# A change to a kernel

A Trainium2 kernel in raw Bass. Each change is traced through the code before it is run; then its result is given, and at the end why.

## The inputs

From the reference program:

~~~python
D_MODEL = 1024
BATCH = 1
SEQ = 256
DEPTH = 1
D_MIX = D_MODEL
D_POOL = D_MIX // 2
POOL_WINDOWS = (2, 4, 8, 16)
N_POOL_GROUPS = len(POOL_WINDOWS)
POOL_GROUP = D_POOL // N_POOL_GROUPS
D_ATTN = D_MIX - D_POOL
HEAD_DIM = 64
N_HEADS = D_ATTN // HEAD_DIM
DILATED_PATTERNS = ((128, 1), (512, 4), (2048, 16))
Q_BLOCK = 128
N_EXPERTS = 32
TOP_K = 4
D_EXPERT = D_MODEL
SWIGLU_LIMIT = 7.0
SWIGLU_ALPHA = 1.702
EPS = 1e-5
NEG_INF = -1e30
kernel_name = 'hybrid_pool_dilated_attn_moe'
_drawn_inputs = setup_inputs
def setup_inputs(seed: int = 0) -> dict:
    key = jax.random.key(seed)
    ks = jax.random.split(key, 14)
    f32 = jnp.float32
    d_in = D_POOL + 3 * D_ATTN
    nrm = lambda k, shape, scale: jax.random.normal(k, shape, f32) * scale
    return {
        'x': nrm(ks[0], (BATCH, SEQ, D_MODEL), 1.0),
        'g_mix': 1.0 + nrm(ks[1], (DEPTH, D_MODEL), 0.02),
        'w_in': nrm(ks[2], (DEPTH, D_MODEL, d_in), D_MODEL ** -0.5),
        'w_pool': nrm(ks[3], (DEPTH, N_POOL_GROUPS, POOL_GROUP, POOL_GROUP), POOL_GROUP ** -0.5),
        'pool_scale': 1.0 + nrm(ks[4], (DEPTH, D_POOL), 0.02),
        'w_out': nrm(ks[5], (DEPTH, D_MIX, D_MODEL), D_MIX ** -0.5),
        'g_ffn': 1.0 + nrm(ks[6], (DEPTH, D_MODEL), 0.02),
        'w_router': nrm(ks[7], (DEPTH, D_MODEL, N_EXPERTS), D_MODEL ** -0.5),
        'b_router': nrm(ks[8], (DEPTH, N_EXPERTS), 0.01),
        'w_gu': nrm(ks[9], (DEPTH, N_EXPERTS, D_MODEL, 2 * D_EXPERT), D_MODEL ** -0.5),
        'b_gu': nrm(ks[10], (DEPTH, N_EXPERTS, 2 * D_EXPERT), 0.01),
        'w_down': nrm(ks[11], (DEPTH, N_EXPERTS, D_EXPERT, D_MODEL), D_EXPERT ** -0.5),
        'b_down': nrm(ks[12], (DEPTH, N_EXPERTS, D_MODEL), 0.01),
        'g_final': 1.0 + nrm(ks[13], (D_MODEL,), 0.02),
    }
def setup_inputs(seed=0):
    import zlib
    import numpy as np
    out = dict(_drawn_inputs(seed))
    spreads = {}
    factors = {'b_gu': 8.0, 'b_down': 8.0, 'g_final': 2.745}
    for name, (base, spread) in spreads.items():
        noise = np.random.default_rng([zlib.crc32(name.encode()), seed]).standard_normal(out[name].shape)
        drawn = base * np.exp(spread * noise) if base else spread * noise
        out[name] = __import__('jax').numpy.asarray(drawn.astype(out[name].dtype))
    for name, factor in factors.items():
        out[name] = (out[name] * factor).astype(out[name].dtype)
    return out
~~~

## The kernel

This version passes the check below. Parts that the changes do not touch are left out, as marked.

~~~python
from contextlib import ExitStack
import concourse.bass as bass
import numpy as np
from concourse import mybir
F32 = mybir.dt.float32
F32R = mybir.dt.float32r
I32 = mybir.dt.int32
U32 = mybir.dt.uint32
ALU = mybir.AluOpType
ACT = mybir.ActivationFunctionType
AX = mybir.AxisListType
P = 128
T, D = 256, 1024
TT = T // P
DC = D // P
DP = 512
DA = 512
# ... lines 18 to 25 left out
N_IN = DP + 3 * DA
# ... lines 27 to 29 left out
GU_U, DN_U = 4, 2
# ... lines 31 to 37 left out
for _name, _w in (("ident", P), ("earlier", P), ("ones", P), ("slots", SLOTS), ("experts", E),
# ... lines 39 to 42 left out
def constants():
# ... lines 44 to 48 left out
    put("ident", np.eye(P))
# ... lines 50 to 62 left out
def hybrid_layer(nc, x, g_mix, w_in, w_pool, pool_scale, w_out, g_ffn, w_router, b_router,
                 w_gu, b_gu, w_down, b_down, g_final, consts, out):
    KB = 1024
    with ExitStack() as ctx:
# ... lines 67 to 71 left out
        def at(name, shape, dt, off):
            size = 4
            for s in shape[1:]:
                size *= s
            assert off + size <= arena_bytes, (name, off, size)
            return nc.alloc_sbuf_tensor_at(name, shape, dt, offset=base + off)
# ... lines 78 to 80 left out
        acc = at("acc", [P, TT, D], F32, 160 * KB)
# ... lines 82 to 94 left out
        h2 = at("h2", [P, TT, D], F32, 184 * KB)
        disp = at("disp", [P, TT, 2, SLOTS], F32, 192 * KB + 256)
        gated = at("gated", [P, TT, 2, 2, SLOTS], F32, 193 * KB + 256)
        gfin = at("gfin", [P, D], F32, 48 * KB)
        outs = at("outs", [P, TT, D], F32, 52 * KB)
        junk3 = [at(f"junk3{t}", [P, D], F32, (184 + 4 * t) * KB) for t in range(TT)]
# ... lines 101 to 113 stand in the diff
        diag = at("diag", [P, TT, P], F32, 184 * KB)
        vecs = at("vecs", [2 * DC + 4, P], F32, 196 * KB + 256)
        mixh = [at("mixh0", [P, DC // 2, T], F32R, 168 * KB), at("mixh1", [P, DC // 2, T], F32R, 176 * KB)]
        mixl = [at("mixl0", [P, DC // 2, T], F32R, 172 * KB), at("mixl1", [P, DC // 2, T], F32R, 180 * KB)]
        pooled = at("pooled", [P, 4, T], F32, 64 * KB)
        wpool = at("wpool", [P, 4, P], F32, 68 * KB)
# ... lines 120 to 129 left out
        junk2 = [at(f"junk2{t}", [P, D], F32, (192 * KB + 256, 188 * KB)[t]) for t in range(TT)]
# ... lines 131 to 133 left out
        top = [0]
        def small(name, shape, dt=F32):
# ... lines 136 to 138 left out
            top[0] += (size + 31) // 32 * 32
            return at(name, shape, dt, top[0] - (size + 31) // 32 * 32)
        top[0] = 197 * KB + 4 * TT * H * (HD + 1)
# ... lines 142 to 156 left out
        top[0] = 197 * KB
# ... lines 158 to 175 left out
        assert top[0] <= 197 * KB + 4 * TT * H * (HD + 1)
        ps = ctx.enter_context(nc.psum_tensor("ps", [P, 8, 512], F32))
        GU = (0, 2)
        Y = (4, 5)
        M = (6, 7)
        ATT = (6, 7, 4, 5)
        def c_(name, rows=P):
            lo, hi = _AT[name]
            return cst[0:rows, lo:hi]
# ... lines 185 to 187 left out
        half_used = sem("half_used")
# ... lines 189 to 195 left out
        down_loaded = [[sem(f"down_loaded{h}{u}") for u in range(DN_U)] for h in range(2)]
# ... lines 197 to 203 left out
        wout_high, wout_low, half_projected = sem("wout_high"), sem("wout_low"), sem("half_projected")
# ... lines 205 to 208 left out
        squares, inv_ready, rstd_ready, scaled = sem("squares"), sem("inv_ready"), sem("rstd_ready"), sem("scaled")
# ... lines 210 to 212 left out
        win_high, win_low, ymix_dve = (
            [sem(f"win_high{h}") for h in range(2)], [sem(f"win_low{h}") for h in range(2)], sem("ymix_dve"))
        diag_ready, rsb_turned, rsb_ready = sem("diag_ready"), sem("rsb_turned"), sem("rsb_ready")
        q_summed, u_summed, k_summed = sem("q_summed"), sem("u_summed"), sem("k_summed")
# ... lines 217 to 224 left out
        half_added, wrt_scaled = sem("half_added"), sem("wrt_scaled")
        projected, h2_turned, h2T_act, h2T_dve, logits = (
            sem("projected"), sem("h2_turned"), sem("h2T_act"), sem("h2T_dve"), sem("logits"))
# ... lines 228 to 237 left out
        first_disp, disp_ready, gated_ready, gathered, xT_ready = (
            sem("first_disp"), sem("disp_ready"), sem("gated_ready"), sem("gathered"), sem("xT_ready"))
        pair_copied, disp_turned, dispT_ready = sem("pair_copied"), sem("disp_turned"), sem("dispT_ready")
        scattered, added, pair_taken = sem("scattered"), sem("added"), sem("pair_taken")
# ... lines 242 to 257 left out
        def _(sp):
            sp.dma_start(cst[:, 0:P], consts[:, 0:P]).then_inc(ident_loaded, 16)
            def load_x(b):
                cols = slice(b * 2 * P, (b + 1) * 2 * P)
                sp.dma_start(acc[:, :, cols], x[0, :, cols].rearrange("(t p) n -> p t n", p=P)).then_inc(x_loaded[b], 16)
            load_x(0)
            sp.dma_start(win[0][0][:, 0:DA], w_in[0, 0:P, DP:DP + DA]).then_inc(q_loaded, 16)
            sp.dma_start(win[0][0][:, DA:HALF], w_in[0, 0:P, DP + DA:DP + 2 * DA]).then_inc(win_loaded[0][0], 16)
            for h in range(2):
                for c in range(1 - h, DC):
                    if h == 0:
                        sp.dma_start(win[0][c][:, :], w_in[0, c * P:(c + 1) * P, DP:DP + 2 * DA]).then_inc(
# ... lines 270 to 274 left out
                    if h == 0 and c < DC // 2:
                        load_x(c)
                    if h == 0 and c == 5:
                        sp.dma_start(cst[:, P:N_CONST], consts[:, P:N_CONST]).then_inc(const_loaded, 16)
            sp.dma_start(wrt[:], w_router[0].rearrange("(c p) e -> p c e", p=P)).then_inc(router_loaded, 16)
# ... lines 280 to 288 stand in the diff
                sp.dma_start(dst, src).then_inc(gu_loaded[half][u], 16)
            def load_gu_piece(e, k, s, loaded):
                src = w_gu[0, bass.ds(e, 1), 4 * (k // 2) * P:4 * (k // 2 + 1) * P, :].rearrange("a (p r) n -> p (a r) n", r=4)
                sp.dma_start(raw[:, s], src[:, 2 * (k % 2):2 * (k % 2) + 2, :]).then_inc(loaded[k], 16)
            def load_halves(e, s):
# ... lines 294 to 298 left out
            def load_down(e, u, s, loaded):
                src = w_down[0, bass.ds(e, 1), :, :].rearrange("a (p r) n -> p (a r) n", r=8)
                sp.dma_start(raw[:, s].rearrange("p b (r n) -> p (b r) n", r=2),
                             src[:, 4 * u:4 * u + 4, :]).then_inc(loaded[u], 16)
            def load_pieces(e, u, s):
                src = w_down[0, bass.ds(e, 1), :, :].rearrange("a (p r) n -> p (a r) n", r=8)
                for v in range(2):
                    sp.dma_start(raw[:, s, v, :].rearrange("p (r n) -> p r n", r=2),
# ... lines 307 to 319 stand in the diff
            load_gu_piece(1, 0, 4, second_loaded)
# ... lines 321 to 329 stand in the diff
            triples = sp.snap(sp.value_load(further[0:1, 0:1], min_val=0, max_val=MORE) + 4)
            def free(i, k):
                before = PRE_U + k - RAW
                sp.wait_ge(unit_used, i * ITER_U + (before if isinstance(i, int) and i == 0 and before < 4 else before + 1))
            def iteration(j, third, last=False, small=None, small_next=None):
# ... lines 335 to 350 left out
                def down(e, u, k, loaded):
                    free(i, k)
                    load_down(e, u, at_(k), loaded)
                k = GU_U
                if j is not None:
                    down(a, 1, k + 1, down_loaded[0])
# ... lines 357 to 364 left out
                else:
                    for u in range(DN_U):
                        down(a + 1, u, k + u, down_loaded[1])
                if not last:
                    gate_up(nxt + 1, ITER_U, 1, small_next)
                    down(nxt, 0, ITER_U + GU_U, down_loaded[0])
# ... lines 371 to 383 left out
            sp.dma_start(gfin[:], g_final.rearrange("(a n) -> a n", a=1).broadcast_to([P, D])).then_inc(gfin_loaded, 16)
# ... lines 385 to 391 left out
        def _(pool):
# ... lines 393 to 407 left out
            for g, w in enumerate(WINDOWS):
                ins = pool.tensor_tensor(pooled[:, g, 0:PAD], window_sums(g)[:, PAD:2 * PAD],
                                         c_("invcount")[:, g * PAD:(g + 1) * PAD], ALU.mult)
# ... lines 411 to 419 left out
        def _(act):
# ... lines 421 to 424 left out
            act.activation(scrap[:, 0:1], c_("ident")[:, 0:1], ACT.Sqrt)
            def win_part(h, c):
                act.wait_ge(win_loaded[h][c], 16)
                act.activation(winh[h][c][:, :], win[h][c][:, :], ACT.Copy).then_inc(win_high[h], 1)
            def turned_high(b):
                act.wait_ge(x_turned, b + 1)
                for c in (2 * b, 2 * b + 1):
                    ins = act.activation(hTh[:, c, :], ps[:, b, (c % 2) * T:(c % 2 + 1) * T], ACT.Copy,
# ... lines 433 to 437 left out
            act.activation(winh[0][0][:, 0:DA], win[0][0][:, 0:DA], ACT.Copy).then_inc(win_high[0], 1)
            act.wait_ge(win_loaded[0][0], 16)
            act.activation(winh[0][0][:, DA:HALF], win[0][0][:, DA:HALF], ACT.Copy).then_inc(win_high[0], 1)
# ... lines 441 to 450 left out
            for t in range(TT):
                act.activation(junk[t][:], acc[:, t, :], ACT.Square, accum_out=ssq[:, t:t + 1]).then_inc(squares, 1)
# ... lines 453 to 458 left out
            act.activation(scrap[:, 1:2], c_("ident")[:, 0:1], ACT.Exp)
            act.wait_ge(q_summed, 1)
            act.activation(qT[:].rearrange("p c t -> p (c t)"), ps[:, 6:8, :].rearrange("p a b -> p (a b)"),
                           ACT.Copy).then_inc(q_ready, 1)
            for c in range(6, DC):
                win_part(1, c)
# ... lines 465 to 471 stand in the diff
            def exps(tile, sm):
                act.wait_ge(max_ready, tile + 1)
                for s in range(H):
                    ins = act.activation(sm[:, s, :], sm[:, s, :], ACT.Exp, bias=nmx[:, tile, s:s + 1],
                                         accum_out=den[:, tile, s:s + 1])
# ... lines 477 to 479 left out
            def copy_probs(n):
                act.wait_ge(probs_turned, n + 1)
                act.activation(prT_of(n), turned_probs(n), ACT.Copy).then_inc(prT_act, 1)
            copy_probs(0)
            copy_probs(2)
# ... lines 485 to 487 left out
            act.activation(vau[:, 1], ps[:, 3, :].rearrange("p (h d) -> p h d", h=H), ACT.Copy,
                           scale=rs[:, 1:2]).then_inc(v_ready, 1)
            copy_probs(4)
            for j in range(4):
                act.wait_ge(attended, j + 1)
                act.activation(mixh[1][:, j, :], ps[:, ATT[j], 0:T],
                               ACT.Copy).then_inc(ymix_ready, 1)
            act.wait_ge(ypool_done, 1)
            for g in range(4):
                ins = act.activation(mixh[0][:, g, :], ps[:, 4 + g // 2, (g % 2) * T:(g % 2 + 1) * T], ACT.Copy,
                                     scale=vecT[:, DC + g:DC + g + 1])
                if g % 2:
                    ins.then_inc(ypool_high, 1)
            act.activation(scrap[:, 2:3], c_("ident")[:, 0:1], ACT.Sqrt)
            def root(t):
# ... lines 503 to 510 stand in the diff
                act.activation(h2T[:, c:c + n, t * P:(t + 1) * P], ps[:, bank, 0:n * P].rearrange("p (c t) -> p c t", c=n),
                               ACT.Copy).then_inc(h2T_act, 1)
# ... lines 513 to 526 stand in the diff
                act.activation(e4[:, t, :], v8[:, t, 0:K], ACT.Exp, bias=nv1[:, t:t + 1],
                               accum_out=s4[:, t:t + 1]).then_inc(exp4_done, 1)
            act.activation(scrap[:, 4:5], c_("ident")[:, 0:1], ACT.Sigmoid)
            def gu_copy(e, half, used):
                act.wait_ge(unit_used, used)
                if not (isinstance(e, int) and e == 0):
                    act.wait_ge(gu_turned, e)
                act.activation(gu[:].rearrange("p (r q) -> p r q", r=8),
                               ps[:, GU[half]:GU[half] + 2, :].rearrange("p a b -> p (a b)").rearrange(
                                   "p (q r) -> p r q", r=8), ACT.Copy).then_inc(gu_copied, 1)
# ... lines 537 to 539 left out
            def y_copy(i, half, used):
# ... lines 541 to 543 left out
                act.activation(ysc[:, half, :], ps[:, Y[half], :], ACT.Copy).then_inc(outputs_ready, 1)
# ... lines 545 to 551 left out
            def iteration(i, last):
# ... lines 553 to 559 left out
                else:
                    act.activation(scrap[:, 5:6], c_("ones")[:, 0:1], ACT.Sqrt)
                    act.wait_ge(unit_used, used(i, ITER_U - GU_U))
                    act.activation(ysc[0:SLOTS, 1, :], ps[0:SLOTS, Y[1], :], ACT.Copy).then_inc(outputs_ready, 1)
# ... lines 564 to 567 left out
            for t in range(TT):
                act.wait_ge(added, last_pair * 4 + 2 + TT + 2 * t)
                act.activation(junk3[t][:], acc[:, t, :], ACT.Square, accum_out=ssq[:, t:t + 1]).then_inc(squares, 1)
# ... lines 571 to 575 left out
            act.activation(outs[:, 0, 0:512], outs[:, 0, 0:512], ACT.Copy, scale=rs[:, 0:1]).then_inc(out_ready[0], 1)
        @block.vector
        def _(dve):
# ... lines 579 to 586 left out
            def win_rest(h, c):
                dve.wait_ge(win_high[h], c + 2 - h)
                dve.tensor_tensor(winl[h][c][:, :], win[h][c][:, :], winh[h][c][:, :].bitcast(F32),
                                  ALU.subtract).then_inc(win_low[h], 1)
# ... lines 591 to 598 left out
            for n, cols in enumerate((slice(0, DA), slice(DA, HALF))):
                dve.wait_ge(win_high[0], n + 1)
                dve.tensor_tensor(winl[0][0][:, cols], win[0][0][:, cols], winh[0][0][:, cols].bitcast(F32),
                                  ALU.subtract).then_inc(win_low[0], 1)
# ... lines 603 to 610 left out
            dve.wait_ge(squares, 2)
            link(dve.tensor_scalar(inv[:], ssq[:], 1.0 / D, EPS, ALU.mult, ALU.add))
# ... lines 613 to 617 left out
            for t in range(TT):
                ins = dve.tensor_scalar(diag[:, t, :], c_("ident"), rs[:, t:t + 1], None, ALU.mult)
# ... lines 620 to 626 left out
                return dve.tensor_tensor(out_, ps[:, bank:bank + 2, :].rearrange("p a (b t) -> p (a b) t", b=2),
                                         bc(rsb[:].rearrange("p (a t) -> p a t", a=1), P, 4, T), ALU.mult)
            dve.wait_ge(rsb_ready, 1)
            dve.wait_ge(k_summed, 1)
            by_rstd(kT[:], 4).then_inc(k_ready, 1)
            for c in range(5, DC):
# ... lines 633 to 639 stand in the diff
                dve.scalar_tensor_tensor(
                    out=sm[:], in0=ps[:, bank:bank + H * keys // 512, :].rearrange("p a (b k) -> p (a b) k", k=keys),
                    scalar=rsq[:, 1 - n:2 - n], in1=bc(c_(lncount).rearrange("p (a k) -> p a k", a=1), P, H, keys),
                    op0=ALU.mult, op1=ALU.add).then_inc(masked, 1)
                dve.wait_ge(masked, n + 1)
# ... lines 645 to 652 left out
            def copy_probs(n):
                dve.wait_ge(probs_turned, n + 1)
                dve.tensor_copy(prT_of(n), turned_probs(n)).then_inc(prT_dve, 1)
            mask_and_max(0, sm1, 4, "lncount1", 2 * P)
            mask_and_max(1, sm0, 4, "lncount0", P)
            wout_rest(4)
            wout_rest(5)
# ... lines 660 to 671 stand in the diff
            copy_probs(5)
            for j in range(4):
                dve.wait_ge(ymix_ready, j + 1)
                dve.tensor_tensor(mixl[1][:, j, :], ps[:, ATT[j], 0:T],
                                  mixh[1][:, j, :].bitcast(F32), ALU.subtract).then_inc(ymix_dve, 1)
            dve.wait_ge(windows_summed, 1)
            for g, w in enumerate(WINDOWS):
# ... lines 679 to 686 stand in the diff
                    out=mixl[0][:, g, :], in0=ps[:, 4 + g // 2, (g % 2) * T:(g % 2 + 1) * T],
                    scalar=vecT[:, DC + g:DC + g + 1],
                    in1=mixh[0][:, g, :].bitcast(F32), op0=ALU.mult, op1=ALU.subtract)
            ins.then_inc(ypool_ready, 1)
            def add_mixer(t, lo, hi, count):
                dve.wait_ge(projected, count)
                return dve.tensor_tensor(acc[:, t, lo * 512:hi * 512],
                                         ps[:, 2 * t + lo:2 * t + hi, :].rearrange("p a b -> p (a b)"),
                                         acc[:, t, lo * 512:hi * 512], ALU.add)
            def copy_turned(count, t, c, n, bank):
                dve.wait_ge(h2_turned, count)
                dve.tensor_copy(h2T[:, c:c + n, t * P:(t + 1) * P],
                                ps[:, bank, 0:n * P].rearrange("p (c t) -> p c t", c=n)).then_inc(h2T_dve, 1)
            def inverse_tile(t, count):
                dve.wait_ge(squares, count + 1)
                link(dve.tensor_scalar(inv[:, t:t + 1], ssq[:, t:t + 1], 1.0 / D, EPS, ALU.mult, ALU.add))
                dve.reciprocal(inv[:, t:t + 1], inv[:, t:t + 1]).then_inc(inv_ready, 1)
            def top(t):
                dve.wait_ge(logits, t + 1)
                dve.wait_ge(rstd_ready, t + 2)
                link(dve.scalar_tensor_tensor(out=lg[:, t, :], in0=ps[:, t, 0:E], scalar=rs[:, t:t + 1],
                                              in1=brt[:], op0=ALU.mult, op1=ALU.add))
                link(dve.max(v8[:, t, :], lg[:, t, :]))
                link(dve.max_index(i8[:, t, :], v8[:, t, :], lg[:, t, :]))
                link(dve.tensor_tensor(onehot[:, t], bc(c_("experts").rearrange("p (a e) -> p a e", a=1), P, K, E),
                                       bc(i8[:, t, 0:K].rearrange("p (k a) -> p k a", a=1), P, K, E), ALU.is_equal))
                dve.tensor_reduce(mask[:, t, :], onehot[:, t].rearrange("p k e -> p e k"), AX.X,
                                  ALU.add).then_inc(mask_ready, 1)
            def first_slots(t, counts):
# ... lines 716 to 719 left out
                return dve.tensor_tensor(disp[:, t, :, :],
                                         bc(c_("slots").rearrange("p (a s) -> p a s", a=1), P, 2, SLOTS),
                                         bc(rank[:, t, 0:2].rearrange("p (a b) -> p a b", b=1), P, 2, SLOTS), ALU.is_equal)
            def gather_copy(job, count):
                dve.wait_ge(gathered, count)
                dve.tensor_tensor(xT[:, 4 * job:4 * job + 4].rearrange("p c e s -> p c (e s)"),
                                  ps[:, M[job], :].rearrange("p (c s) -> p c s", c=4),
                                  bc(gT[:, 4 * job:4 * job + 4].rearrange("p (c a) -> p c a", a=1), P, 4, P),
                                  ALU.mult).then_inc(xT_ready, 1)
            dve.wait_ge(router_loaded, 32)
            dve.wait_ge(gT_loaded, 16)
            for c in range(DC):
# ... lines 732 to 748 stand in the diff
            top(1)
            dve.tensor_scalar(nv1[:], v8[:, :, 0], -1.0, None, ALU.mult).then_inc(top_ready, 1)
            first_slots(1, ps[:, 3, 0:E]).then_inc(disp_ready, 1)
            dve.wait_ge(exp4_done, 2)
            link(dve.reciprocal(r4[:], s4[:]))
# ... lines 754 to 758 left out
            link(dve.scalar_tensor_tensor(out=over[:], in0=c_("limits"), scalar=most[:, 0:1], in1=c_("triples"),
# ... lines 760 to 773 left out
            def build_gated(count):
                dve.wait_ge(pair_copied, count)
                for t in range(TT):
                    for a in range(2):
                        ins = dve.tensor_scalar(gated[:, t, a, :, :],
                                                bc(c_("slots").rearrange("p (a s) -> p a s", a=1), P, 2, SLOTS),
                                                rpair[:, t, a:a + 1], cpair[:, t, a:a + 1], ALU.is_equal, ALU.mult)
                ins.then_inc(gated_ready, 1)
            def build_disp(e):
                for t in range(TT):
                    mine = rank[:, t, bass.ds(e, 2)].rearrange("p (a b) -> p a b", b=1)
                    ins = dve.tensor_tensor(disp[:, t, :, :],
                                            bc(c_("slots").rearrange("p (a s) -> p a s", a=1), P, 2, SLOTS),
# ... lines 787 to 806 left out
            turned = ps[:, M[0]:M[0] + 2, :].rearrange("p a (m s) -> p (a m) s", s=SLOTS)
# ... lines 808 to 820 left out
            def add_scattered(i, job):
                dve.wait_ge(scattered, i * 4 - 4 + (job + 1))
                part = acc[:, job // 2, (job % 2) * 512:(job % 2 + 1) * 512]
                dve.tensor_tensor(part, ps[:, M[job % 2], :], part, ALU.add).then_inc(added, 1)
            dve.wait_ge(biasT_ready, 4)
            clip(0, 0)
            def iteration(i, last):
                swiglu(i * 2, 0)
                if not isinstance(i, int):
                    for job in range(4):
                        add_scattered(i, job)
                dve.wait_ge(disp_turned, i + 1)
                dve.tensor_copy(dispT[:].rearrange("p a t q -> p (a t q)"), ps[:, M[0], :]).then_inc(dispT_ready, 1)
# ... lines 834 to 854 left out
            for job in range(4):
                dve.wait_ge(scattered, last_pair * 4 + (job + 1))
                part = acc[:, job // 2, (job % 2) * 512:(job % 2 + 1) * 512]
                dve.tensor_tensor(part, ps[:, job, :], part, ALU.add).then_inc(added, 1)
            def weigh(t, h):
                cols = slice(h * 512, (h + 1) * 512)
                return dve.scalar_tensor_tensor(out=outs[:, t, cols], in0=acc[:, t, cols], scalar=rs[:, t:t + 1],
                                                in1=gfin[:, cols], op0=ALU.mult, op1=ALU.mult)
            inverse_tile(0, 2 * TT + 1)
            dve.wait_ge(gfin_loaded, 16)
            dve.wait_ge(added, last_pair * 4 + 4 + TT)
            dve.tensor_tensor(outs[:, 0, 0:512], acc[:, 0, 0:512], gfin[:, 0:512], ALU.mult).then_inc(out_weighted, 1)
# ... lines 867 to 873 left out
        def _(pe):
            def mm(out_, lhsT, rhs, start=True, stop=True, shared=False):
                return pe.matmul(out_, lhsT, rhs, start=start, stop=stop, skip_group_check=shared)
            pe.wait_ge(ident_loaded, 16)
            def turn_x(b):
                pe.wait_ge(x_loaded[b], 16)
                for c in (2 * b, 2 * b + 1):
                    for t in range(TT):
                        ins = pe.transpose(ps[:, b, (c % 2) * T + t * P:(c % 2) * T + (t + 1) * P],
                                           acc[:, t, c * P:(c + 1) * P], c_("ident"))
                ins.then_inc(x_turned, 1)
            for _ in range(3):
                mm(ps[:, 4, 0:P], c_("ident"), c_("ident"))
            turn_x(0)
            pe.wait_ge(vec_loaded, 48)
            pe.transpose(ps[:, 7, 0:2 * DC + 4], vecs[:], c_("ident", 2 * DC + 4)[:, 0:2 * DC + 4]).then_inc(vec_turned, 1)
            def by_channel(c, bank, h, column):
                last = c == DC - 1
                for j in range(4):
                    o = ps[:, bank + j // 2, (j % 2) * T:(j % 2 + 1) * T]
                    cols = slice(column + j * P, column + (j + 1) * P)
                    first = c == 0
                    mm(o, winh[h][c][:, cols], hTh[:, c, :], start=first and j % 2 == 0, stop=False, shared=True)
                    mm(o, winh[h][c][:, cols], hTl[:, c, :], start=False, stop=False, shared=True)
                    ins = mm(o, winl[h][c][:, cols], hTh[:, c, :], start=False, stop=last, shared=True)
                return ins
            def first_chunk(parts):
                for product, (w, x_) in enumerate(((winh, hTh), (winh, hTl), (winl, hTh))):
                    if product == 1:
                        pe.wait_ge(hTl_ready, 1)
                    for n, (bank, column) in enumerate(parts):
                        if product != 1:
                            pe.wait_ge((win_low if product else win_high)[0], n + 1)
                        for j in range(4):
                            mm(ps[:, bank + j // 2, (j % 2) * T:(j % 2 + 1) * T],
                               w[0][0][:, column + j * P:column + (j + 1) * P], x_[:, 0, :],
                               start=product == 0 and j % 2 == 0, stop=False, shared=True)
            def by_token(c, h, column):
                first, last = c == 0, c == DC - 1
                for t in range(TT):
                    o, cols, tok = ps[:, 2 + t, :], slice(column, column + DA), slice(t * P, (t + 1) * P)
                    mm(o, hTh[:, c, tok], winh[h][c][:, cols], start=first, stop=False)
                    mm(o, hTh[:, c, tok], winl[h][c][:, cols], start=False, stop=False)
                    ins = mm(o, hTl[:, c, tok], winh[h][c][:, cols], start=False, stop=last)
                return ins
            for _ in range(5):
                mm(ps[:, 5, 0:P], c_("ident"), c_("ident"))
# ... lines 921 to 924 left out
            for c in range(1, DC):
# ... lines 926 to 928 left out
                pe.wait_ge(win_low[0], c + 2)
                q = by_channel(c, 6, 0, 0)
                k = by_channel(c, 4, 0, DA)
                if c == 6:
                    pe.wait_ge(const_loaded, 16)
                    pe.wait_ge(diag_ready, 1)
                    for t in range(TT):
                        ins = mm(ps[:, 2, t * P:(t + 1) * P], c_("ones"), diag[:, t, :])
# ... lines 937 to 939 left out
            def score(n, bank, keys):
                tile = 1 - n
                for h in range(H):
# ... lines 943 to 945 left out
                    ins = mm(ps[:, bank + s // per, (s % per) * keys:(s % per + 1) * keys],
# ... lines 947 to 949 left out
            for c in range(4):
                pe.wait_ge(win_low[1], c + 1)
                by_channel(c, 0, 1, 0)
                v = by_token(c, 1, DP)
# ... lines 954 to 957 left out
                if c == 1:
                    pe.wait_ge(masked, 1)
                    score(1, 4, P)
            v.then_inc(half_used, 1)
            def project(t, n, chunks):
# ... lines 963 to 986 stand in the diff
            pe.wait_ge(prT_act, 1)
            turn_probs(4)
            pe.wait_ge(prT_dve, 1)
            turn_probs(5)
            def attend(j, kb):
                for a in range(2):
                    rows, s = slice(a * HD, (a + 1) * HD), 4 * a + j
                    ins = mm(ps[rows, ATT[j], kb * P:T], vau[:, kb, 2 * j + a, :],
# ... lines 995 to 1004 left out
            for j in range(2):
                attend(j, 0).then_inc(attended, 1)
            for j in range(2, 4):
                attend(j, 1)
                attend(j, 0).then_inc(attended, 1)
# ... lines 1010 to 1016 stand in the diff
                    for g in range(4):
                        ins = mm(ps[:, 4 + g // 2, (g % 2) * T:(g % 2 + 1) * T], wpool[:, g, :], pooled[:, g, :])
                    ins.then_inc(ypool_done, 1)
                pe.wait_ge(wout_low, c - 3)
                for t in range(TT):
                    for n in range(2):
# ... lines 1023 to 1032 stand in the diff
                return ins
            def route(t, chunks):
# ... lines 1035 to 1085 stand in the diff
                        ins = mm(ps[:, M[job], (c % 4) * P:(c % 4 + 1) * P],
                                 h2[:, t, c * P:(c + 1) * P],
                                 disp[:, t, :, :], start=t == 0, stop=t == TT - 1)
                ins.then_inc(gathered, 1)
            def gu_unit(half, c, s, count, pieces=None):
                r = c % 2
# ... lines 1092 to 1098 left out
                for b in range(2):
                    for h in range(2):
                        col = h * FE + b * 512
                        weights = early[:, r, col:col + 512] if s is None else raw[:, s, r, col:col + 512]
                        ins = mm(ps[h * SLOTS:(h + 1) * SLOTS, GU[half] + b, :], xT[:, c, half, :],
# ... lines 1104 to 1107 left out
            def down_unit(half, u, s, count, last=False):
                if not last:
                    pe.wait_ge(down_loaded[half][u], count * 16)
                for r in range(4):
# ... lines 1112 to 1114 left out
                    for h in range(2):
                        col = r % 2 * D + h * 512
                        ins = mm(ps[h * SLOTS:(h + 1) * SLOTS, Y[half], :], actT[:, half, m, :],
                                 raw[:, s, r // 2, col:col + 512], start=m == 0, stop=m == DC - 1)
                ins.then_inc(unit_used, 1)
            def turn_gu(e):
                pe.wait_ge(gu_copied, e + 1)
                for m in range(DC):
                    ins = pe.transpose(ps[:, M[m // 4], (m % 4) * P:(m % 4 + 1) * P],
                                       gu[:, m * P:(m + 1) * P], c_("ident"))
                ins.then_inc(gu_turned, 1)
            def scatter(t, biases):
                for h in range(2):
                    rows = slice(h * SLOTS, (h + 1) * SLOTS)
                    if biases:
                        mm(ps[:, M[h], :], combT[rows, t, :], bdown[rows, :], stop=False)
                    for a in range(2):
                        ins = mm(ps[:, M[h], :], dispT[rows, a, t, :], ysc[rows, a, :],
# ... lines 1133 to 1144 left out
            for t in range(TT):
                ins = pe.transpose(ps[:, 4, t * P:(t + 1) * P], comb2[:, t, :], c_("ident"))
# ... lines 1147 to 1151 left out
            def iteration(j, third, last, first=False, biases=False, pieces=None):
                i = number(j, third)
                for k in range(DC):
# ... lines 1155 to 1165 left out
                    if k == 2 and not first:
                        pe.wait_ge(added, i * 4 - 4 + (TT + 2))
                        scatter(1, biases)
                    if k == 3:
                        if not first:
                            pe.wait_ge(added, i * 4 - 4 + (TT + 3))
                        pe.wait_ge(gated_ready, i + 1)
                        for a in range(2):
                            for t in range(TT):
                                ins = pe.transpose(ps[:, M[0], (2 * a + t) * P:(2 * a + t + 1) * P],
                                                   gated[:, t, a, :, :].rearrange("p c s -> p (c s)"), c_("ident"))
# ... lines 1177 to 1179 left out
                if not last:
# ... lines 1181 to 1183 left out
                    if not first:
                        pe.wait_ge(added, i * 4 - 4 + (TT + 4))
# ... lines 1186 to 1189 left out
                else:
                    pe.wait_ge(dispT_ready, i + 1)
                    pe.wait_ge(added, i * 4 - 4 + (TT + 4))
# ... lines 1193 to 1211 left out
            def last_scatter(a, t):
                for h in range(2):
                    rows = slice(h * SLOTS, (h + 1) * SLOTS)
                    ins = mm(ps[:, 2 * t + h, :], dispT[rows, a, t, :], ysc[rows, a, :], start=a == 0, stop=a == 1)
# ... lines 1216 to 1230 left out
_INS = ["x", "g_mix", "w_in", "w_pool", "pool_scale", "w_out", "g_ffn", "w_router", "b_router",
        "w_gu", "b_gu", "w_down", "b_down", "g_final"]
def kernel(**inputs):
# ... lines 1234 to 1241 left out
    args.append(nc.dram_tensor("out", (1, T, D), F32, kind="ExternalOutput").ap())
# ... lines 1243 to 1245 left out
~~~

## The check

Each version is built for the chip and then run in the instruction-level simulator with its race detector on. The run must end, and the outputs must be finite and agree with the reference within bounds. A version can fail by a data race, a semaphore race, a deadlock, NaN or inf, wrong values, a read of memory that it has not written, or a refusal by the build. The simulator fills memory that was never written with NaN and refuses most reads of bytes that still belong to an earlier tile.

## Change 1, to the kernel above

~~~diff
--- before.py
+++ after.py
@@ -101,13 +101,14 @@
         def win_at(h, c, high):
             if h == 0:
                 return (64 + 32 * high + 4 * c) * KB
-            return (((16, 32), (0, 48))[c // 4][high] + 4 * (c % 4)) * KB
+            return ((16 + 16 * high + 4 * c) if c < 4 else ((0, 48)[c // 6] + 8 * high + 4 * (c % 2))) * KB
         win = [[at(f"win{h}{c}", [P, HALF], F32, win_at(h, c, 0)) for c in range(DC)] for h in range(2)]
         winl = [[at(f"winl{h}{c}", [P, HALF], F32R, win_at(h, c, 0)) for c in range(DC)] for h in range(2)]
         winh = [[at(f"winh{h}{c}", [P, HALF], F32R, win_at(h, c, 1)) for c in range(DC)] for h in range(2)]
-        wout = at("wout", [P, DC, D], F32, 128 * KB)
-        woutl = at("woutl", [P, DC, D], F32R, 128 * KB)
-        wouth = at("wouth", [P, DC, D], F32R, 96 * KB)
+        WOUT_HIGH, WOUT_LOW = (128, 96, 112, 120), (136, 104, 144, 152)
+        wout = [at(f"wout{b}", [P, 2, D], F32, WOUT_LOW[b] * KB) for b in range(DC // 2)]
+        woutl = [at(f"woutl{c}", [P, D], F32R, (WOUT_LOW[c // 2] + 4 * (c % 2)) * KB) for c in range(DC)]
+        wouth = [at(f"wouth{c}", [P, D], F32R, (WOUT_HIGH[c // 2] + 4 * (c % 2)) * KB) for c in range(DC)]
         hTh = at("hTh", [P, DC, T], F32R, 168 * KB)
         hTl = at("hTl", [P, DC, T], F32R, 176 * KB)
         junk = [at(f"junk{t}", [P, D], F32, (188 + 4 * t) * KB + 256) for t in range(TT)]
@@ -280,9 +281,11 @@
             sp.dma_start(brt[:], b_router.broadcast_to([P, E])).then_inc(router_loaded, 16)
             sp.dma_start(gT[:].rearrange("p (k r) -> p k r", r=4),
                          g_ffn.rearrange("a (k p r) -> p (a k) r", p=P, r=4)).then_inc(gT_loaded, 16)
-            for b in (2, 3, 0, 1):
-                sp.dma_start(wout[:, 2 * b:2 * b + 2, :], w_out[0, 2 * b * P:2 * (b + 1) * P, :].rearrange(
+            def load_wout(b):
+                sp.dma_start(wout[b][:], w_out[0, 2 * b * P:2 * (b + 1) * P, :].rearrange(
                     "(c p) n -> p c n", p=P)).then_inc(wout_loaded[b], 16)
+            for b in (2, 3, 0):
+                load_wout(b)
             def load_gu(e, u, s, half):
                 dst = raw[:, s:s + 2].rearrange("p b r n -> p (b r n)")
                 src = w_gu[0, bass.ds(e, 1), 4 * u * P:4 * (u + 1) * P, :].rearrange("a (p r) n -> p (a r n)", r=4)
@@ -307,13 +310,15 @@
                                  src[:, 4 * u + 2 * v:4 * u + 2 * v + 2, :]).then_inc((halves_loaded, piece_loaded)[u][v], 16)
             sp.wait_ge(q_summed, 1)
             sp.wait_ge(k_summed, 1)
+            load_wout(1)
             sp.dma_start(wpool[:], w_pool[0].rearrange("g c d -> c g d")).then_inc(wpool_loaded, 16)
             sp.wait_ge(half_used, 1)
             load_gu(0, 0, 1, 0)
+            sp.wait_ge(half_used, 2)
+            load_down(0, 1, 0, down_loaded[0])
             sp.wait_ge(win_used, 1)
             first_rows = w_gu[0, 0:1, 4 * P:8 * P, :].rearrange("a (p r) n -> p (a r) n", r=4)
             sp.dma_start(raw[:, 3], first_rows[:, 0:2, :]).then_inc(gu_loaded[0][1], 16)
-            load_down(0, 1, 0, down_loaded[0])
             sp.wait_ge(attended, 4)
             load_gu_piece(1, 1, 5, second_loaded)
             sp.wait_ge(ypool_done, 1)
@@ -321,9 +326,10 @@
             sp.wait_ge(half_projected, 1)
             sp.dma_start(early[:], first_rows[:, 2:4, :]).then_inc(early_loaded, 16)
             load_gu_piece(1, 3, 7, second_loaded)
+            sp.wait_ge(half_projected, 2)
+            load_down(0, 0, 8, down_loaded[0])
             sp.wait_ge(projected, 3)
             load_gu_piece(1, 2, 6, second_loaded)
-            load_down(0, 0, 8, down_loaded[0])
             sp.wait_ge(logits, 2)
             sp.dma_start(bgu[:], b_gu[0]).then_inc(bgu_loaded, 16)
             sp.wait_ge(rounds_ready, 1)
@@ -465,7 +471,7 @@
             def wout_part(c):
                 if c % 2 == 0:
                     act.wait_ge(wout_loaded[c // 2], 16)
-                act.activation(wouth[:, c, :], wout[:, c, :], ACT.Copy).then_inc(wout_high, 1)
+                act.activation(wouth[c][:, :], wout[c // 2][:, c % 2, :], ACT.Copy).then_inc(wout_high, 1)
             act.wait_ge(k_summed, 1)
             for c in (4, 5, 6, 7, 0):
                 wout_part(c)
@@ -503,8 +509,9 @@
                 act.wait_ge(inv_ready, t + 2)
                 act.activation(rs[:, t:t + 1], inv[:, t:t + 1], ACT.Sqrt).then_inc(rstd_ready, 1)
                 act.wait_ge(rstd_ready, t + 2)
-                act.activation(h2[:, t, :].rearrange("p (u r q) -> p u q r", u=2, r=4),
-                               acc[:, t, :].rearrange("p (u q r) -> p u q r", u=2, r=4), ACT.Copy,
+            def scale_half(t, u):
+                act.activation(h2[:, t, u * 512:(u + 1) * 512].rearrange("p (r q) -> p q r", r=4),
+                               acc[:, t, u * 512:(u + 1) * 512].rearrange("p (q r) -> p q r", r=4), ACT.Copy,
                                scale=rs[:, t:t + 1]).then_inc(scaled, 1)
             def copy_turned(count, t, c, n, bank):
                 act.wait_ge(h2_turned, count)
@@ -513,14 +520,18 @@
             act.wait_ge(added, 1)
             act.activation(junk2[0][:], acc[:, 0, :], ACT.Square, accum_out=ssq[:, 0:1]).then_inc(squares, 1)
             copy_turned(1, 0, 0, 4, 4)
-            root(0)
             act.wait_ge(half_added, 1)
             act.activation(junk2[1][:, 0:512], acc[:, 1, 0:512], ACT.Square, accum_out=ssqh[:, 0:1]).then_inc(squares, 1)
-            copy_turned(3, 1, 0, 4, 6)
+            root(0)
+            scale_half(0, 0)
             act.wait_ge(added, 2)
             act.activation(junk2[1][:, 512:D], acc[:, 1, 512:D], ACT.Square, accum_out=ssqh[:, 1:2]).then_inc(squares, 1)
+            copy_turned(3, 1, 0, 4, 6)
             copy_turned(4, 1, 4, 2, 7)
+            scale_half(0, 1)
             root(1)
+            scale_half(1, 0)
+            scale_half(1, 1)
             act.activation(scrap[:, 3:4], c_("ones")[:, 0:1], ACT.Exp)
             act.wait_ge(top_ready, 1)
             for t in range(TT):
@@ -633,7 +644,7 @@
                 win_rest(1, c)
             def wout_rest(c):
                 dve.wait_ge(wout_high, (c + 4) % DC + 1)
-                dve.tensor_tensor(woutl[:, c, :], wout[:, c, :], wouth[:, c, :].bitcast(F32),
+                dve.tensor_tensor(woutl[c][:, :], wout[c // 2][:, c % 2, :], wouth[c][:, :].bitcast(F32),
                                   ALU.subtract).then_inc(wout_low, 1)
             def mask_and_max(n, sm, bank, lncount, keys):
                 dve.wait_ge(scores, n + 1)
@@ -660,12 +671,11 @@
             normalise(0, sm1, 2 * P)
             wout_rest(6)
             normalise(1, sm0, P)
+            copy_probs(1)
+            copy_probs(3)
+            wout_rest(7)
             dve.wait_ge(u_summed, 1)
             by_rstd(uT[:, :, PAD:W], 0).then_inc(u_ready, 1)
-            copy_probs(1)
-            copy_probs(3)
-            for c in (7, 0, 1):
-                wout_rest(c)
             dve.wait_ge(win_used, 1)
             dve.tensor_scalar(vau[:, 0], ps[:, 2, :].rearrange("p (h d) -> p h d", h=H), rs[:, 0:1], None,
                               ALU.mult).then_inc(v_ready, 1)
@@ -679,8 +689,8 @@
                 ins = dve.scalar_tensor_tensor(out=pooled[:, g, PAD:T], in0=window_sums(g)[:, 2 * PAD:W], scalar=1.0 / w,
                                                in1=uT[:, g, 2 * PAD:W], op0=ALU.mult, op1=ALU.subtract)
             ins.then_inc(means_ready, 1)
-            wout_rest(2)
-            wout_rest(3)
+            for c in range(4):
+                wout_rest(c)
             for g in range(4):
                 dve.wait_ge(ypool_high, g // 2 + 1)
                 ins = dve.scalar_tensor_tensor(
@@ -732,17 +742,17 @@
                 ins = dve.tensor_scalar(wrt[:, c, :], wrt[:, c, :], vecT[:, DC + 4 + c:DC + 5 + c], None, ALU.mult)
             ins.then_inc(wrt_scaled, 1)
             add_mixer(0, 0, 2, 1).then_inc(added, 1)
+            add_mixer(1, 0, 1, 2).then_inc(half_added, 1)
             copy_turned(2, 0, 4, 4, 5)
             inverse_tile(0, 2)
-            add_mixer(1, 0, 1, 2).then_inc(half_added, 1)
-            top(0)
             dve.wait_ge(projected, 3)
             for q in range(2):
                 cols = slice(512 + q * 256, 768 + q * 256)
                 dve.tensor_tensor(acc[:, 1, cols], ps[:, 3, q * 256:(q + 1) * 256], acc[:, 1, cols], ALU.add).then_inc(
                     added if q else half_added, 1)
+            top(0)
+            copy_turned(4, 1, 6, 2, 4)
             first_slots(0, ps[:, 5, 0:E]).then_inc(first_disp, 1)
-            copy_turned(4, 1, 6, 2, 4)
             dve.wait_ge(squares, 5)
             link(dve.tensor_tensor(ssq[:, 1:2], ssqh[:, 0:1], ssqh[:, 1:2], ALU.add))
             inverse_tile(1, 4)
@@ -963,24 +973,29 @@
                 tok, cols, o = slice(t * P, (t + 1) * P), slice(n * 512, (n + 1) * 512), ps[:, 2 * t + n, :]
                 for c in chunks:
                     high, low = mixh[c // 4][:, c % 4, tok], mixl[c // 4][:, c % 4, tok]
-                    mm(o, high, wouth[:, c, cols], start=c == 4, stop=False)
-                    mm(o, high, woutl[:, c, cols], start=False, stop=False)
-                    ins = mm(o, low, wouth[:, c, cols], start=False, stop=c == 3)
+                    mm(o, high, wouth[c][:, cols], start=c == 4, stop=False)
+                    mm(o, high, woutl[c][:, cols], start=False, stop=False)
+                    ins = mm(o, low, wouth[c][:, cols], start=False, stop=c == 3)
                 return ins
             def turn_probs(n):
                 for j in range(4):
                     src = sm0[:, 4 * (n - 4) + j, :] if n >= 4 else sm1[:, 2 * n + j // 2, (j % 2) * P:(j % 2 + 1) * P]
                     ins = pe.transpose(ps[:, 4 + n % 4, j * P:(j + 1) * P], src, c_("ident"))
                 ins.then_inc(probs_turned, 1)
-            for c in range(4, DC):
+            for c in range(4, 6):
                 pe.wait_ge(win_low[1], c + 1)
-                u = by_channel(c, 0, 1, 0)
-            u.then_inc(u_summed, 1)
+                by_channel(c, 0, 1, 0)
+                v = by_token(c, 1, DP)
+            v.then_inc(half_used, 1)
             pe.wait_ge(normalised, 1)
             pe.wait_ge(masked, 2)
             for n in range(4):
                 turn_probs(n)
-            for c in range(4, DC):
+            for c in range(6, DC):
+                pe.wait_ge(win_low[1], c + 1)
+                u = by_channel(c, 0, 1, 0)
+            u.then_inc(u_summed, 1)
+            for c in range(6, DC):
                 v = by_token(c, 1, DP)
             v.then_inc(win_used, 1)
             pe.wait_ge(normalised, 2)
@@ -1010,7 +1025,8 @@
             pe.wait_ge(u_ready, 1)
             for c in range(4, DC):
                 pe.wait_ge(ymix_dve, c - 3)
-                if c == DC - 1:
+                if c == 6:
+                    pe.wait_ge(ymix_dve, 4)
                     pe.wait_ge(pooled_ready, 1)
                     pe.wait_ge(means_ready, 1)
                     pe.wait_ge(wpool_loaded, 16)
@@ -1023,10 +1039,15 @@
                         ins = project(t, n, (c,))
             ins.then_inc(half_projected, 1)
             pe.wait_ge(ypool_ready, 1)
+            pe.wait_ge(wout_low, 6)
+            for t in range(TT):
+                for n in range(2):
+                    ins = project(t, n, range(2))
+            ins.then_inc(half_projected, 1)
             pe.wait_ge(wout_low, DC)
-            project(0, 0, range(4))
-            project(0, 1, range(4)).then_inc(projected, 1)
-            project(1, 0, range(4)).then_inc(projected, 1)
+            project(0, 0, range(2, 4))
+            project(0, 1, range(2, 4)).then_inc(projected, 1)
+            project(1, 0, range(2, 4)).then_inc(projected, 1)
             def turn_chunks(t, chunks, bank):
                 for n, c in enumerate(chunks):
                     ins = pe.transpose(ps[:, bank, n * P:(n + 1) * P], acc[:, t, c * P:(c + 1) * P], c_("ident"))
@@ -1035,51 +1056,49 @@
                 for c in chunks:
                     ins = mm(ps[:, t, 0:E], h2T[:, c, t * P:(t + 1) * P], wrt[:, c, :], start=c == 0, stop=c == DC - 1)
                 return ins
-            def first_gather(t, job):
-                for c in range(4 * job, 4 * job + 4):
-                    ins = mm(ps[:, M[job], (c % 4) * P:(c % 4 + 1) * P],
+            def first_gather(t, chunks):
+                for c in chunks:
+                    ins = mm(ps[:, M[c // 4], (c % 4) * P:(c % 4 + 1) * P],
                              h2[:, t, c * P:(c + 1) * P],
                              disp[:, t, :, :], start=t == 0 and c % 4 == 0, stop=t == TT - 1, shared=True)
                 return ins
             pe.wait_ge(added, 1)
             turn_chunks(0, range(4), 4).then_inc(h2_turned, 1)
             turn_chunks(0, range(4, DC), 5).then_inc(h2_turned, 1)
-            project(1, 1, range(2))
+            project(1, 1, range(2, 4)).then_inc(projected, 1)
             pe.wait_ge(wrt_scaled, 1)
             pe.wait_ge(h2T_act, 1)
             pe.wait_ge(h2T_dve, 1)
             route(0, range(DC)).then_inc(logits, 1)
             pe.wait_ge(half_added, 1)
             turn_chunks(1, range(4), 6).then_inc(h2_turned, 1)
-            project(1, 1, range(2, 4)).then_inc(projected, 1)
+            pe.wait_ge(half_added, 2)
+            turn_chunks(1, (4, 5), 7)
+            pe.wait_ge(added, 2)
+            turn_chunks(1, (6, 7), 4).then_inc(h2_turned, 1)
             pe.wait_ge(mask_ready, 1)
             mm(ps[:, 5, 0:E], c_("earlier"), mask[:, 0, :]).then_inc(ranked, 1)
             pe.wait_ge(h2T_act, 2)
             route(1, range(4))
-            for _ in range(3):
-                mm(ps[:, 2, 0:P], c_("ident"), c_("ident"))
-            pe.wait_ge(half_added, 2)
-            turn_chunks(1, (4, 5), 7)
-            pe.wait_ge(added, 2)
-            turn_chunks(1, (6, 7), 4).then_inc(h2_turned, 1)
-            for _ in range(4):
-                mm(ps[:, 2, 0:P], c_("ident"), c_("ident"))
             pe.wait_ge(h2T_act, 3)
             pe.wait_ge(h2T_dve, 2)
             route(1, range(4, DC)).then_inc(logits, 1)
             mm(ps[:, 3, 0:E], c_("ones"), mask[:, 0, :], stop=False, shared=True)
             pe.wait_ge(first_disp, 1)
             pe.wait_ge(scaled, 1)
-            first_gather(0, 0)
-            first_gather(0, 1)
+            first_gather(0, range(4))
+            pe.wait_ge(scaled, 2)
+            first_gather(0, range(4, 6))
             pe.wait_ge(mask_ready, 2)
             mm(ps[:, 3, 0:E], c_("earlier"), mask[:, 1, :], start=False, shared=True).then_inc(ranked, 1)
+            first_gather(0, range(6, DC))
             mm(ps[:, 5, 0:E], c_("ones"), mask[:, 0, :], stop=False)
             mm(ps[:, 5, 0:E], c_("ones"), mask[:, 1, :], start=False).then_inc(ranked, 1)
             pe.wait_ge(disp_ready, 1)
-            pe.wait_ge(scaled, 2)
-            first_gather(1, 0).then_inc(gathered, 1)
-            first_gather(1, 1).then_inc(gathered, 1)
+            pe.wait_ge(scaled, 3)
+            first_gather(1, range(4)).then_inc(gathered, 1)
+            pe.wait_ge(scaled, 4)
+            first_gather(1, range(4, DC)).then_inc(gathered, 1)
             def gather(job):
                 for c in range(4 * job, 4 * job + 4):
                     for t in range(TT):
~~~

### Trace

**Step 1, the diff in order.**
1. `win_at`, h = 1: chunks 4 to 7 move. `wout`, `woutl`, `wouth` split into per-pair and per-chunk tensors with new offsets.
2. SP: `load_wout` for b = 2, 3, 0 early, and b = 1 after `q_summed`/`k_summed`. `load_down(0,1,0)` follows `half_used` 2, `load_down(0,0,8)` follows `half_projected` 2.
3. ACT: `wout_part` renamed operands; `scale_half` replaces one scaling op, so `scaled` counts halves; tail reordered.
4. DVE: `wout_rest` operands and order, `copy_probs(1)`/`(3)` earlier, `add_mixer(1,0,1,2)`, `top(0)`, `copy_turned(4,...)` moved.
5. PE: window chunks 4, 5 before `turn_probs`, pool matmuls at c == 6, a second `half_projected`, `project` splits, routing order, `first_gather` by chunks, dummy matmuls gone.

**Step 2, the window map.** c = 0..3: low 16 + 4c, high 32 + 4c, so 16..48 KB as before. c = 4: low 0, high 8. c = 5: low 4, high 12. c = 6: `c // 6` = 1, low 48, high 56. c = 7: low 52, high 60. All are 4 KB and disjoint. The pair 4, 5 fills 0..16 and the pair 6, 7 fills 48..64. One `raw` slot is 2 × 2048 × 4 = 16 KB; its base is in left-out lines, but slots 1 and 2 loaded after chunks 0..3 fit a base of 0. Slot 0 is then 0..16 and slot 3 is 48..64.

**Step 3, is slot 0 overwritten too early?** SP waits `half_used` 2. PE raises the first at the end of c = 3 and the second on `by_token(5, ...)`, after `by_channel` for 4 and 5. The Trainium skill's TensorE page has matmuls start and complete in program order, so every read of 0..16 is over. The ACT and DVE accesses precede `win_low[1]` 6, on which PE waited (`c + 1` at c = 5). Slot 3 still waits `win_used`, raised after chunk 7. Ordered.

**Step 4, the `wout` map.** High: b0 128..136, b1 96..104, b2 112..120, b3 120..128. Low: b0 136..144, b1 104..112, b2 144..152, b3 152..160. Together they tile 96..160, and `acc` starts at 160. `woutl[c]` lies on `wout[c // 2][:, c % 2]`, so `wout_rest(c)` overwrites only the chunk that ACT has already copied, by `wout_high`.

**Step 5, against `winh[0]` at 96..128.** Does the b = 1 DMA at 104..112 hit `winh` chunks 2, 3? It follows `q_summed` and `k_summed`, PE's last uses of half 0. ACT writes `wouth` 4..7 at 112..128 after `act.wait_ge(k_summed, 1)`. The early loads at 136..160 were also early loads before. Tensors in left-out lines that might sit at 104..112 cannot be seen; no printed line puts one there.

**Step 6, releases of `wout`.** `half_projected` 1: chunks 4..7 are finished, freeing 112..128 and 144..160; slot 7 is 112..128. `half_projected` 2: chunks 0, 1 in all four banks, freeing 128..144, which is slot 8. `projected` 3: now on `project(1, 1, range(2, 4))`, the last reader of chunks 2, 3, freeing 96..112 for slot 6. Each load matches its release. SP waits in the order in which PE signals.

**Step 7, `wout_low` counts.** DVE order is now 4, 5, 6, 7, then 0, 1, 2, 3. PE's `c - 3` for c = 4..7 needs 1..4, met by `wout_rest(7)`. The wait for 6 covers 0 and 1, the wait for DC covers 2 and 3. `wout_rest` waits `(c + 4) % DC + 1`: 1..4, then 5..8. ACT's calls for 1..3 are left out.

**Step 8, does PE cycle with DVE on the probabilities?** DVE runs `copy_probs(1)` before waiting `u_summed`. PE's `turn_probs` 0..3 needs `normalised` 1 and `masked` 2 only, both earlier on DVE, and comes before `u_summed`. No cycle. PE then writes banks 0, 1 and 2, 3 while copies read 4..7, so no bank conflict. `by_channel` and `by_token` use `start` only at c = 0, so the partial sums survive the interruption.

**Step 9, pool matmuls at c == 6.** They overwrite banks 4, 5, which are `ATT[2]` and `ATT[3]`. The loop's wait gives only `ymix_dve` 3, but the new `pe.wait_ge(ymix_dve, 4)` covers all DVE reads. Each of those waited `ymix_ready j + 1`, so the ACT reads are over too. `means_ready` is raised before `wout_rest(0..3)`, so PE's wait for it does not depend on them.

**Step 10, projection.** Each bank starts at c = 4, adds 5..7, 0, 1, 2, 3 and stops at c = 3. `project(1,1,range(2,4))` needs no separate 0, 1 pass, since the new loop did it. DVE adds read banks 0, 1 at `projected` 1, bank 2 at 2, bank 3 at 3.

**Step 11, the routing tail.**
- ACT: square to 3, copy 1, `half_added` 1, square to 4, `root(0)`, `scale_half(0,0)`, `added` 2, square to 5, copies 3 and 4.
- DVE: `added` 1, `half_added` 1, copy 2, `inverse_tile(0,2)` on `squares` 3, `projected` 3, `half_added` 2, `added` 2, `top(0)`.
- PE: chunks of t = 0, `projected` 3, `route(0)`, t = 1 turns, then `mask_ready` 1.

`top(0)` needs `logits` 1 and `rstd_ready` 2. PE gets to `logits` 1 with `h2T_act` 1 and `h2T_dve` 1, both earlier; `root(0)` needs `inv_ready` 2, raised before `top(0)`. PE raises `h2_turned` 4 before blocking on `mask_ready`, so DVE's `copy_turned(4,1,6,2,4)` can finish. No cycle.

**Step 12, banks in that tail.** Turning (6, 7) into bank 4 follows `h2T_act` 1. Bank 5 for `earlier` follows `h2T_dve` 1. Bank 3 for `ones` follows `added` 2. The second use of bank 5 follows `first_disp`. Gathers in 6 and 7 follow `h2T_act` 3. DVE's `top(0)` reads bank 0 while PE writes 6, 7 and 4. All are separate.

**Step 13, `first_gather` and `scaled`.** c = 0 and c = 4 start banks 6 and 7; c = 6, 7 after the bank 3 matmul have no `start`, and bits of bank 7 stay clear from c = 4, so they overwrite. The `scaled` order is (0,0), (0,1), (1,0), (1,1); waits 1, 2, 3, 4 name exactly those halves. The permutation "(r q)" per 512 columns equals the former u = 2 form.

**Step 14, `junk2` overlap.** `junk2[1]` is 188..192, the bytes of `h2` t = 1. `scale_half(1, ...)` runs after `root(1)`, which waits `inv_ready` 3, itself behind `squares` 5. `scale_half(0, ...)` writes 184..188 only. `junk2[0]` overlaps `disp`, but `first_slots(0)` follows `squares` 3. `rs` is read after `rstd_ready` inside `root`.

**Step 15, weighing.** No printed line gives a fault. The riskiest new access is the early `load_down(0, 0, 8)` over `wouth`/`woutl` 0, 1, closed by `sp.wait_ge(half_projected, 2)` behind PE's chunks 0, 1 in all banks. Doubt remains over hidden tenants of 104..112 and 48..64 and ACT's unseen `wout_part` calls. The forecast is a pass.

Verdict before the run: it passes the check (chance of passing: 85 in 100).

### Result

The version passed the check. It also gave the right result on a Trainium2 chip.

## Why change 1 passed

A near version read memory that it had not written, or went out of bounds:

~~~text
RuntimeError: Attempt to read data for sbuf tensor wout4_128 (id: 86) accessed memory that's potentially conflicting with
  - wout22_122 (line 77, 
~~~

From that version to this one:

~~~diff
--- before.py
+++ after.py
@@ -107,6 +107,5 @@
         winh = [[at(f"winh{h}{c}", [P, HALF], F32R, win_at(h, c, 1)) for c in range(DC)] for h in range(2)]
         WOUT_HIGH, WOUT_LOW = (128, 96, 112, 120), (136, 104, 144, 152)
-        wout2 = [at(f"wout2{b}", [P, 2, D], F32, WOUT_LOW[b] * KB) for b in range(DC // 2)]
-        wout = [at(f"wout{c}", [P, D], F32, (WOUT_LOW[c // 2] + 4 * (c % 2)) * KB) for c in range(DC)]
+        wout = [at(f"wout{b}", [P, 2, D], F32, WOUT_LOW[b] * KB) for b in range(DC // 2)]
         woutl = [at(f"woutl{c}", [P, D], F32R, (WOUT_LOW[c // 2] + 4 * (c % 2)) * KB) for c in range(DC)]
         wouth = [at(f"wouth{c}", [P, D], F32R, (WOUT_HIGH[c // 2] + 4 * (c % 2)) * KB) for c in range(DC)]
@@ -284,5 +283,5 @@
                          g_ffn.rearrange("a (k p r) -> p (a k) r", p=P, r=4)).then_inc(gT_loaded, 16)
             def load_wout(b):
-                sp.dma_start(wout2[b][:], w_out[0, 2 * b * P:2 * (b + 1) * P, :].rearrange(
+                sp.dma_start(wout[b][:], w_out[0, 2 * b * P:2 * (b + 1) * P, :].rearrange(
                     "(c p) n -> p c n", p=P)).then_inc(wout_loaded[b], 16)
             for b in (2, 3, 0):
@@ -473,5 +472,5 @@
                 if c % 2 == 0:
                     act.wait_ge(wout_loaded[c // 2], 16)
-                act.activation(wouth[c][:, :], wout[c][:, :], ACT.Copy).then_inc(wout_high, 1)
+                act.activation(wouth[c][:, :], wout[c // 2][:, c % 2, :], ACT.Copy).then_inc(wout_high, 1)
             act.wait_ge(k_summed, 1)
             for c in (4, 5, 6, 7, 0):
@@ -525,5 +524,4 @@
             act.activation(junk2[1][:, 0:512], acc[:, 1, 0:512], ACT.Square, accum_out=ssqh[:, 0:1]).then_inc(squares, 1)
             root(0)
-            act.wait_ge(squares, 3)
             scale_half(0, 0)
             act.wait_ge(added, 2)
@@ -533,5 +531,4 @@
             scale_half(0, 1)
             root(1)
-            act.wait_ge(squares, 5)
             scale_half(1, 0)
             scale_half(1, 1)
@@ -648,5 +645,5 @@
             def wout_rest(c):
                 dve.wait_ge(wout_high, (c + 4) % DC + 1)
-                dve.tensor_tensor(woutl[c][:, :], wout[c][:, :], wouth[c][:, :].bitcast(F32),
+                dve.tensor_tensor(woutl[c][:, :], wout[c // 2][:, c % 2, :], wouth[c][:, :].bitcast(F32),
                                   ALU.subtract).then_inc(wout_low, 1)
             def mask_and_max(n, sm, bank, lncount, keys):
~~~

The easiest place to break is the split of `wout`. Each pair of chunks is loaded by one DMA into `wout[b]`. ACT then reads it in `act.activation(wouth[c][:, :], wout[c // 2][:, c % 2, :], ACT.Copy)`, and DVE reads it in `wout_rest` the same way. Writer and readers share one tensor name, and `act.wait_ge(wout_loaded[c // 2], 16)` orders the first read after the load.

The near version kept identical addresses but loaded through `wout2[b]` and read through `wout[c]`, a second tensor laid over the same bytes. Its message shows a read of `wout4` refused because the bytes potentially conflict with `wout22`, that is `wout2` with b = 2. That fits `wout_part(4)`, ACT's first such call.

The deciding rule comes from the message and the stated check: for most reads, bytes must be read under the tensor that last wrote them. Other aliases keep it. `woutl[c]` overlies `wout`, but DVE writes it under that name before PE reads it, behind `wout_low`.

The near version's extra waits, `act.wait_ge(squares, 3)` and `act.wait_ge(squares, 5)`, are not needed: `root` waits `inv_ready`, which DVE raises only after `squares` 3 and 5. The near version on a chip: not run.

The trace in hindsight. The forecast was right. 

Steps 3, 6, 9 and 14 close the reuse of slot 0, of slots 6, 7 and 8, of banks 4 and 5, and of `junk2`, all correctly on recount. Step 4 comes nearest the near version's fault: it sets `woutl[c]` on `wout[c // 2][:, c % 2]`, but it never says that the DMA writes the very name that ACT and DVE read.

Step 2 rested on a guessed `raw` base of 0, step 5 on unseen tenants of 104..112, and step 7 on left-out ACT calls for chunks 1 to 3. The pass in the simulator and the right result on the chip reveal no fault from these.

To carry over. When one SBUF tensor is split into several at fixed offsets, check that every read of the loaded bytes goes through the same tensor that the load wrote, since most reads of them at an equal address under another name are refused by the simulator.
